# A change to a kernel

A Trainium2 kernel in raw Bass. Each change is traced through the code before it is run; then its result is given, and at the end why.

## The inputs

From the reference program:

~~~python
D_MODEL = 1024
BATCH = 1
SEQ = 512
DEPTH = 2
GRID_W = 64
CTX_LEN = 256
N_MIXERS = 2
N_A_LAYERS = (DEPTH + 1) // 2
N_B_LAYERS = DEPTH // 2
CHUNK = 64
EPS = 1e-6
N_MOD = 6
A_HEADS = 8
A_DK = D_MODEL // 16
A_DV = D_MODEL // 8
A_PROJ = 2 * A_HEADS * A_DK + 2 * A_HEADS * A_DV + 4 * A_HEADS
CONV_W = 5
B_HEADS = 8
B_DK = D_MODEL // B_HEADS
B_DV = D_MODEL // B_HEADS
B_PROJ = 2 * B_HEADS * B_DK + 2 * B_HEADS * B_DV
ROPE_BASE = 10000.0
N_EXPERTS = 16
EXPERT_FF = D_MODEL
CAPACITY_FACTOR = 2
DEPTH_2 = 1
MIX_WIDTH = D_MODEL
DA_HEADS = 4
DA_QK_DIM = 64
DA_V_DIM = 2 * DA_QK_DIM
DA_WIDTH = DA_HEADS * DA_V_DIM
GLA_HEADS = 4
GLA_V_DIM = 64
GLA_K_DIM = GLA_V_DIM // 2
GLA_WIDTH = GLA_HEADS * GLA_V_DIM
GLA_GATE_RANK = 16
GLA_GATE_NORM = 16.0
GLA_CHUNK = 64
POOL_WINDOWS = (2, 4, 8, 16)
POOL_GROUPS = 4
POOL_WIDTH = MIX_WIDTH - DA_WIDTH - GLA_WIDTH
POOL_GROUP_DIM = POOL_WIDTH // POOL_GROUPS
DA_Q_COLS = DA_HEADS * 2 * DA_QK_DIM
DA_V_COLS = DA_WIDTH
def setup_inputs(seed=0):
    out = dict(first_inputs(seed))
    for name, value in second_inputs(seed + 1).items():
        if name != "x":
            out[name + "_2"] = value
    return out
def setup_inputs(seed=0):
    import zlib
    import numpy as np
    out = dict(_drawn_inputs(seed))
    spreads = {}
    factors = {'norm_mix_g': 4.553,
     'norm_ffn_g': 4.888,
     'mlstm_conv_b': 8.0,
     'mlstm_igate_b': 8.0,
     'mlstm_head_norm_g': 5.833,
     'ret_group_norm_g': 8.0,
     'lambda_vecs_2': 5.166,
     'gla_gate_b_2': 5.596}
    for name, (base, spread) in spreads.items():
        noise = np.random.default_rng([zlib.crc32(name.encode()), seed]).standard_normal(out[name].shape)
        drawn = base * np.exp(spread * noise) if base else spread * noise
        out[name] = jnp.asarray(drawn.astype(out[name].dtype))
    for name, factor in factors.items():
        out[name] = (out[name] * factor).astype(out[name].dtype)
    return out
~~~

## The kernel

This version passes the check below. Parts that the changes do not touch are left out, as marked.

~~~python
from contextlib import ExitStack
import numpy as np
import concourse.bass as bass
from concourse import mybir
F32 = mybir.dt.float32
U32 = mybir.dt.uint32
ACT = mybir.ActivationFunctionType
ALU = mybir.AluOpType
AX_X = mybir.AxisListType.X
P = 128
D = 1024
KT = D // P
LAT, CTX = 512, 256
TOK = LAT + CTX
LT, CT = LAT // P, CTX // P
TT = LT + CT
# ... lines 17 to 20 left out
A_DK, DV = 64, 128
CONV_W = 5
EXPERTS = 16
CAP_LAT, CAP_CTX = 2 * LAT // EXPERTS, 2 * CTX // EXPERTS
GROUP = 32
# ... lines 26 to 44 left out
BOTH = ((0, LAT), (LAT, TOK))
LATENT = ((0, LAT),)
# ... lines 47 to 64 left out
class Steps:
    def __init__(self, eng, sem, at=0):
        self.eng, self.sem, self.at = eng, sem, at
    def __call__(self, ins):
        self.at += 1
        ins.then_inc(self.sem, 1)
        self.eng.wait_ge(self.sem, self.at)
class Kept:
    def __init__(self, nc, ctx):
        sb = lambda n, s: ctx.enter_context(nc.sbuf_tensor(n, s, F32))
        self.x = sb("x_feat", [P, KT, TOK])
        self.h = sb("h_feat", [P, KT, TOK])
        self.sumsq = sb("sumsq", [P, TOK])
        self.total = sb("total", [P, TT, 2])
        self.vec = sb("vec", [P, VEC_N, 1])
        self.mod = sb("mod", [P, DEPTH, 2, N_MOD * KT, 1])
        self.gain = sb("gain", [P, DEPTH, 2, 2, KT, 1])
        self.cond = sb("cond", [P, KT, 32])
        self.ident = sb("ident", [P, P])
        self.ones = sb("ones", [P, P])
    def col(self, name, n=0):
        return self.vec[:, VEC_AT[name] + n, :]
# ... lines 87 to 89 left out
def square_sums(ctx, nc, K, name, parts, ready, sq=None, pairs=False):
    if sq is None:
        sq = ctx.enter_context(nc.sbuf_tensor(f"{name}_sq", [P, 2, TOK], F32))
    def squares(act, sig, c=None):
# ... lines 94 to 104 left out
        step = Steps(pool, sig["sq_summed"])
# ... lines 106 to 117 left out
        for w, _, _ in layers:
# ... lines 119 to 121 left out
        self.sig = Signals(nc, name)
# ... lines 123 to 126 left out
        layer = max(n for n in range(len(self.layers)) if self.first[n] <= g)
# ... lines 128 to 131 left out
        _, kt, cols = self.layers[self.at]
        return self.slots[:, (self.first[self.at] + c) % self.SLOTS, 0:kt * cols].rearrange("p (k n) -> p k n", k=kt)
    def fill(self, sp, free, limit=None):
# ... lines 135 to 141 left out
    def wait(self, eng, c):
        g = self.first[self.at] + c
        eng.wait_ge(self.landed[g % self.SLOTS], 16 * (g // self.SLOTS + 1))
# ... lines 145 to 150 left out
        sb = lambda n, s: ctx.enter_context(nc.sbuf_tensor(f"{name}_{n}", s, F32))
        pb = lambda n, s: ctx.enter_context(nc.psum_tensor(f"{name}_{n}", s, F32))
        self.K, self.dram, self.sig, self.parts = K, dram, sig, parts
        self.w = sb("ada_w", [P, KT, D])
        self.row = sb("ada_row", [P, D // 4])
        self.ps, self.ps_t = pb("ada_ps", [P, 512]), pb("ada_pst", [P, 512])
    def products(self, pe, n, landed):
        sig = self.sig
# ... lines 159 to 173 left out
        sig, K = self.sig, self.K
        layer, part = self.parts[n]
        dve.wait_ge(sig["ada_turned"], n + 1)
        turned = self.ps_t[:, 0:2 * P].rearrange("p (b c r) -> p c b r", b=2, c=4)
        at = VEC_AT["ada_b"] + layer * 48 + part * KT
        bias = K.vec[:, at:at + KT, 0].rearrange("p (c b) -> p c b", b=2)
# ... lines 180 to 191 left out
class SideModulations(Modulations):
    PIECES = 4
    def __init__(self, nc, ctx, K, dram, sig, name, parts, room=None, blocks=None):
        sb = lambda n, s: ctx.enter_context(nc.sbuf_tensor(f"{name}_{n}", s, F32))
        self.K, self.dram, self.sig, self.parts = K, dram, sig, parts
        self.w = (sb("ada_w", [P, 2, D])[:] if room is None else room).rearrange("p q (c n) -> p q c n", c=4) \
            if blocks is None else blocks
        self.row = sb("ada_row", [P, D // 4])
        self.bank = bank = ctx.enter_context(nc.psum_tensor(f"{name}_ada_ps", [P, 512], F32))
        self.ps, self.ps_t = bank[:, 0:256], bank[:, 256:512]
# ... lines 202 to 204 left out
        layer, part = self.parts[m // self.PIECES]
# ... lines 206 to 208 left out
        sig = self.sig
# ... lines 210 to 230 left out
        self.K, self.dram, self.sig, self.rooms = K, dram, Signals(nc, "late"), (sixth, last)
# ... lines 232 to 238 left out
        self.row, self.ps, self.ps_t = row, bank[:, 0:256], bank[:, 256:512]
    def tensor(self, pe):
        sig = self.sig
        for n, (a, b) in enumerate(self.CUTS):
            pe.wait_ge(sig[f"landed_{n}"], 16)
            for k in range(a, b):
                for c in range(4):
                    mm = pe.matmul(self.ps[32 * c:32 * c + 32, :], self.K.cond[:, k], self.tile(k)[:, c * 256:(c + 1) * 256],
                                   start=(k == 0), stop=(k == KT - 1), skip_group_check=True)
        mm.then_inc(sig["product"], 1)
        pe.wait_ge(sig["row"], 1)
        for b in range(2):
            mm = pe.transpose(self.ps_t[:, b * P:(b + 1) * P], self.row[:, b * P:(b + 1) * P], self.K.ident[:])
        mm.then_inc(sig["turned"], 1)
    def keep_row(self, dve):
        dve.wait_ge(self.sig["product"], 1)
        dve.tensor_copy(self.row[:], self.ps).then_inc(self.sig["row"], 1)
    def finish(self, dve):
        K = self.K
        dve.wait_ge(self.sig["turned"], 1)
        turned = self.ps_t.rearrange("p (b c r) -> p c b r", b=2, c=4)
        bias = K.cols("ada_b", KT).rearrange("p (c b) -> p c b", b=2)
# ... lines 261 to 264 left out
    sig = Signals(nc, "first")
# ... lines 266 to 268 left out
        ps_c = ctx.enter_context(nc.psum_tensor("first_psc", [P, 512], F32))
        root = K.total[:, 0:TT, 0]
# ... lines 271 to 273 left out
            def _(sp):
                sp.dma_start(K.vec[:, :, 0], dram["vec"]).then_inc(sig["vec"], 16)
                for n, (a, b) in enumerate(halves):
                    sp.dma_start(K.x[:, a:b], dram["x"][:, a:b]).then_inc(sig[f"x_{n}"], 16)
                sp.dma_start(K.ident[:], dram["ident"]).then_inc(sig["ident"], 16)
                for n, (a, b) in enumerate(halves):
                    sp.dma_start(mods.w[:, a:b], dram["ada_w"][0, 1][:, a:b]).then_inc(sig[f"w_{n}"], 16)
                prefetch(sp)
            @block.scalar
            def _(act):
                act.wait_ge(sig["vec"], 16)
                act.wait_ge(sig["cleared"], 1)
                for r, who in enumerate(("c", "c_ctx")):
                    ins = act.activation(K.cond[:, :, r], K.cols(who, KT), ACT.Silu)
                ins.then_inc(sig["cond"], 1)
                for k in range(KT):
                    if k % 4 == 0:
                        act.wait_ge(sig[f"x_{k // 4}"], 16)
                    act.activation(K.h[:, k], K.x[:, k], ACT.Square).then_inc(sig["squared"], 1)
                act.wait_ge(sig["summed"], 1)
                act.activation(K.sumsq[:], ps_q[:, 0:TOK], ACT.Copy).then_inc(sig["kept"], 1)
                act.wait_ge(sig["columns"], 1)
                act.activation(root, ps_c[:, 0:TT], ACT.Sqrt, bias=K.col("eps"), scale=1.0 / (32 * D)).then_inc(sig["root"], 1)
            @block.gpsimd
            def _(pool):
                pool.memset(K.ones[:], 1.0).then_inc(sig["ones"], 1)
# ... lines 300 to 317 left out
            def _(dve):
                dve.memset(K.cond[:], 0.0).then_inc(sig["cleared"], 1)
                dve.wait_ge(sig["vec"], 16)
                dve.wait_ge(sig["root"], 1)
                dve.reciprocal(root, root)
                mods.evacuate(dve, 0)
    sig.release()
def dense(nc, K, dram, name, feed, rhs, segments, evacuate, by_token=0, engine="vector", beside=None, limit=None, between=None):
    _, kt, cols = feed.layers[feed.at]
    chunks = feed.chunks()
    per_chunk = by_token or cols // P
    sig = Signals(nc, name)
# ... lines 330 to 332 left out
        work = beside.get(which, (None, None))[when]
# ... lines 334 to 339 left out
        ps = ctx.enter_context(nc.psum_tensor(f"{name}_ps", [P, 2, 1024], F32))
        with nc.Block() as block:
            @block.sync
            def _(sp):
                other(sp, "sync", 0)
                feed.fill(sp, 0, limit)
                for c in range(chunks):
                    if feed.asked < (limit or feed.first[-1]):
                        sp.wait_ge(tile_done, (c + 1) * per_chunk)
                        feed.fill(sp, c + 1, limit)
                other(sp, "sync", 1)
            @block.gpsimd
            def _(pool):
                other(pool, "gpsimd", 0)
                other(pool, "gpsimd", 1)
# ... lines 355 to 391 left out
                def _(act):
                    other(act, "scalar", 0)
# ... lines 394 to 396 left out
                def _(dve):
                    other(dve, "vector", 0)
                    other(dve, "vector", 1)
    feed.done()
    sig.release()
def seven(nc, K, dram, name, feed, rhs, sums, evacuate, make=True, by_token=False, mods=(), room=None, on_scalar=None,
          after=None, beside=None, limit=None, norm=None):
    _, kt, cols = feed.layers[feed.at]
    pair = by_token or cols == P
    half, hk = rhs.shape[2] // 2, kt // 2
    width = cols if pair else cols // 2
    groups = feed.chunks() // (2 if pair else 1)
# ... lines 409 to 411 left out
    sig = Signals(nc, name)
# ... lines 413 to 429 left out
        S = ctx.enter_context(nc.sbuf_tensor(f"{name}_s", [P, 2, 3, hk, width], F32))
        keep = ctx.enter_context(nc.sbuf_tensor(f"{name}_keep", [P, 4, N], F32))
        first, fifth, U, V = (keep[:, n] for n in range(4))
        ps = ctx.enter_context(nc.psum_tensor(f"{name}_ps", [P, 7, 512], F32))
        side = SideModulations(nc, ctx, K, dram, sig, name, mods, room) if mods else None
        bank = lambda c, n: ps[:, 6 if n == 3 else 3 * (c % 2) + n, 0:N]
# ... lines 436 to 441 left out
            def _(sp):
                if "sync" in beside:
                    beside["sync"](sp, sig)
                feed.fill(sp, 0, limit)
                if side:
                    side.load(sp, 0)
                for c, (g, t) in enumerate(items):
                    for at in range(7):
                        m = piece_after.get((c, at))
                        if m is not None and m + 1 < 4 * len(mods):
                            side.load(sp, m + 1)
                    if t == per - 1 and feed.asked < (limit or feed.first[-1]):
                        sp.wait_ge(sig["product"], 7 * (c + 1))
                        feed.fill(sp, (g + 1) * (2 if pair else 1), limit)
            @block.gpsimd
            def _(pool):
                if "gpsimd" in beside:
                    beside["gpsimd"](pool, sig)
# ... lines 460 to 601 left out
    for room, n, half in rooms:
# ... lines 603 to 622 left out
class Norm:
    def __init__(self, K, segments, gain, shift, given=False, late=None):
        self.K, self.segments, self.gain, self.shift, self.given, self.late = K, segments, gain, shift, given, late
        self.tiles = segments[-1][1] // P
    def begin(self, nc, ctx, sig, name, ps, columns):
        self.sig, self.ps, self.columns = sig, ps, columns
        sb = lambda n, s: ctx.enter_context(nc.sbuf_tensor(f"{name}_{n}", s, F32))
        self.root = sb("norm_root", [P, TT])
        self.diag = self.K.sumsq[:].rearrange("p (t i) -> p t i", i=P)
    def wait(self, eng, k):
        eng.wait_ge(self.sig["normed"], k + 1)
    def tensor(self, pe):
        K, sig = self.K, self.sig
        if not self.given:
            for t in range(self.tiles):
                mm = pe.matmul(self.columns[:, t:t + 1], K.sumsq[:, t * P:(t + 1) * P], K.ones[:, 0:1], start=True, stop=True)
            mm.then_inc(sig["norm_summed"], 1)
        pe.wait_ge(sig["norm_diag"], 1)
        for a, b in self.segments:
            mm = pe.matmul(self.ps[:, a:b], K.ones[:], self.K.sumsq[:, a:b], start=True, stop=True)
        mm.then_inc(sig["norm_spread"], 1)
        if self.late:
            self.late.tensor(pe)
    def scalar(self, act, meanwhile=None):
        K, sig = self.K, self.sig
        if not self.given:
            act.wait_ge(sig["norm_summed"], 1)
            act.activation(self.root[:, 0:self.tiles], self.columns[:, 0:self.tiles], ACT.Sqrt, bias=K.col("eps"),
                           scale=1.0 / D).then_inc(sig["norm_root"], 1)
# ... lines 652 to 661 left out
    def vector(self, dve):
        K, sig, n = self.K, self.sig, self.tiles
        inverse = K.total[:, 0:n, 0]
# ... lines 665 to 672 left out
        for k in range(KT):
# ... lines 674 to 676 left out
            ins.then_inc(sig["scaled" if self.shift else "normed"], 1)
# ... lines 678 to 681 left out
class DoubleNorm:
    def __init__(self, K, once):
        self.K, self.once = K, once
    def begin(self, nc, ctx, sig, name, ps, columns):
        self.sig, self.ps = sig, ps
        sb = lambda n, s: ctx.enter_context(nc.sbuf_tensor(f"{name}_{n}", s, F32))
        self.mean, self.s, self.gains = sb("norm_mean", [P, LT]), sb("norm_s", [P, LT]), sb("norm_gains", [P, KT, 1])
        self.diag = sb("norm_diag", [P, 2, LT, P])
    def wait(self, eng, k):
        eng.wait_ge(self.sig["normed"], k + 1)
    def tensor(self, pe):
        for n in range(2):
            pe.wait_ge(self.sig["norm_diag"], n + 1)
            pe.matmul(self.ps[:, n * LAT:(n + 1) * LAT], self.K.ones[:], self.diag[:, n].rearrange("p t i -> p (t i)"),
                      start=True, stop=True).then_inc(self.sig["norm_spread"], 1)
    def scalar(self, act):
        K, sig = self.K, self.sig
        act.wait_ge(sig["norm_mean"], 1)
        act.activation(self.s[:], self.mean[:], ACT.Sqrt, bias=K.col("eps"), scale=1.0 / D).then_inc(sig["norm_root"], 1)
        act.wait_ge(sig["norm_spread"], 2)
        act.activation(self.once[:], self.ps[:, LAT:2 * LAT], ACT.Copy).then_inc(sig["once"], 1)
    def vector(self, dve):
        K, sig = self.K, self.sig
        step = Steps(dve, sig["norm_dve"])
        r = K.total[:, 0:LT, 0]
        spread = lambda col: (K.ident[:].unsqueeze(1).to_broadcast([P, LT, P]), col.unsqueeze(2).to_broadcast([P, LT, P]))
# ... lines 708 to 713 left out
        dve.tensor_tensor(self.diag[:, 0], *spread(self.s[:]), ALU.mult).then_inc(sig["norm_diag"], 1)
        dve.tensor_tensor(self.diag[:, 1], *spread(r), ALU.mult).then_inc(sig["norm_diag"], 1)
# ... lines 716 to 720 left out
def modulated_norm(K, layer, part, segments, given=False, late=None):
    return Norm(K, segments, lambda r, k: K.gain[:, layer, part, r, k, :],
                lambda r, k: K.mod[:, layer, r, 3 * part * KT + k, :], given, late)
# ... lines 724 to 743 left out
    steps(dve.tensor_tensor(out, s, y, ALU.subtract))
def log_sigmoid_on_scalar(act, sig, key, y):
    act.wait_ge(sig[key + "_abs"], 1)
# ... lines 747 to 783 stand in the diff
                        sp.dma_start(by_rows("acc")[:, tt], zero[:]).then_inc(sig["zeroed"], 16)
                prefetch(sp)
                sp.wait_ge(sig["h_turned"], 2 * nt)
                prefetch_into_h(sp)
                if zero is not None:
# ... lines 789 to 882 stand in the diff
    both = nt == TT
    ns = CAP_LAT + (CAP_CTX if both else 0)
    G = ns // GROUP
    name = f"moe{layer}"
    streams = [(0, LT, 0, CAP_LAT)] + ([(LT, TT, CAP_LAT, ns)] if both else [])
    h_rows = dram[f"h_rows{layer}"]
    QUARTER = D // 4
    GATE, UP, DOWN = 0, 1, 2
    LAST, LATE = EXPERTS - 1, EXPERTS - 2
# ... lines 892 to 900 left out
    with ExitStack() as ctx:
        sb = lambda n, s, t=F32: ctx.enter_context(nc.sbuf_tensor(f"{name}_{n}", s, t))
        rows_id = sb("rows_id", [P, G, EXPERTS], U32)
        gates = sb("gates", [P, G, EXPERTS, 1])
        place = sb("place", [P, G, EXPERTS, 1])
        SLOTS = 12 if both else 14
        ring = sb("ring", [P, SLOTS, 2, D])
        sig = Signals(nc, name)
        flat_h = K.h[:].rearrange("p k t -> p (k t)")
        guests = [flat_h[:, n * 2 * D:(n + 1) * 2 * D].rearrange("p (m d) -> p m d", m=2) for n in range(3)]
        if not both:
            guests.append(K.x[:, :, LAT:TOK].rearrange("p (m q) c -> p m q c", m=2))
# ... lines 913 to 918 stand in the diff
            return ring[:, slot(n)] if slot(n) < SLOTS else guests[slot(n) - SLOTS]
        def has_landed(pe, n):
            pe.wait_ge(landed[slot(n)], 16 if n < AHEAD else 16 * ((n - AHEAD) // SLOTS + 2))
        def load_chunk(sp, n):
            chunk, to = dram[f"experts{layer}"][source[n]], home(n)
            if len(to.shape) == 4:
# ... lines 925 to 940 stand in the diff
            count = sbs("count", [P, LAT])
            alone_y = sbs("alone_y", [P, 2, G, QUARTER])
            last_y = alone_y[:, LAST % 2]
            onehot = sbs("onehot", [P, 2, G, LAT])
            sq = ring[:, 0:2].rearrange("p s m d -> p (s m d)").rearrange("p (n t) -> p n t", t=LAT)
            table = sbs("table", [P, 1])
            weigh = sbs("weigh", [P, KT, GROUP])
            ps = sub.enter_context(nc.psum_tensor(f"{name}_ps", [P, 8, 512], F32))
            sums_by_token = ps[:, 6, 0:GROUP * nt].rearrange("p (t n) -> p t n", n=GROUP)
            kept_sums = sbs("kept_sums", [P, len(streams) * P])
# ... lines 951 to 955 left out
            def product(pe, e, part, chunks=range(4), groups=range(G)):
                for c in chunks:
# ... lines 958 to 962 left out
                    for m in range(2):
                        k = 2 * c + m
                        for g in groups:
                            turned = hid_t[:, g] if part == DOWN else xs[:, e % 2, g]
# ... lines 967 to 972 left out
            units = [(r, dt) for r in range(len(streams)) for j in range(2) for dt in range(j, KT, 2)]
# ... lines 974 to 977 left out
            ROUND = len(units) // 4
            batches = [range(b, b + 4) for b in range(0, len(units), 4)]
            span = lambda u: (streams[units[u][0]][1] - streams[units[u][0]][0]) * P
            with nc.Block() as block:
                @block.sync
                def _(sp):
                    sp.dma_start(count[:], dram["count"]).then_inc(sig["count"], 16)
                    for n in range(AHEAD, len(source)):
                        last_user = n - AHEAD if n < AHEAD + SLOTS else n - SLOTS
                        sp.wait_ge(sig["w_used"], last_user + 1)
# ... lines 988 to 999 stand in the diff
                            pool.wait_ge(sig["added"], 16 * G * e)
                        acc = dram[f"acc{layer}"]
# ... lines 1002 to 1011 stand in the diff
                def _(pe):
                    def add_alone(e, batch):
                        at = ROUND * ALONE.index(e) + batch[0] // 4
                        if at >= 1:
                            pe.wait_ge(sig["alone_summed"], 4 * at)
                        if both:
                            for u in batch:
                                r, dt = units[u]
                                t0, t1, _, _ = streams[r]
# ... lines 1021 to 1025 left out
                    def spread_result(batch, result, which, place, begin, done):
                        r = units[batch[0]][0]
                        groups = range(streams[r][2] // GROUP, streams[r][3] // GROUP)
# ... lines 1029 to 1042 left out
                    def token_sums(batch):
                        for u in batch:
                            r, dt = units[u]
                            t0, t1, _, _ = streams[r]
# ... lines 1047 to 1055 left out
                    for e in range(LAST):
# ... lines 1057 to 1059 left out
                        if not both and e >= 1:
                            pe.wait_ge(sig["onehot"], G * e)
                            pe.wait_ge(sig["y"], e)
                            add_alone(e - 1, batches[0])
                        pe.wait_ge(sig["xs"], G + e + 1)
# ... lines 1065 to 1076 left out
                    pe.wait_ge(sig["onehot"], G * (2 if both else LAST))
                    pe.wait_ge(sig["y"], LAST)
                    pe.wait_ge(sig["silu"], EXPERTS)
                    add_alone(LATE, batches[0])
                    pe.wait_ge(sig["hid_t"], EXPERTS)
# ... lines 1082 to 1085 left out
                    pe.wait_ge(sig["onehot"], G * (2 if both else EXPERTS))
                    pe.wait_ge(sig["alone_summed"], len(units) * len(ALONE))
                    pe.wait_ge(sig["last_y"], len(streams))
# ... lines 1089 to 1099 left out
                def _(act):
# ... lines 1101 to 1109 left out
                    for e in range(LAST):
                        gate(e + 1)
                        if not both:
                            act.wait_ge(sig["w_used"], used_up(e, DOWN))
                            act.activation(alone_y[:, e % 2].rearrange("p g c -> p (g c)"), lat_ps(DOWN),
                                           ACT.Copy).then_inc(sig["y"], 1)
                    if both:
                        act.wait_ge(sig["added"], 16 * G * LATE)
# ... lines 1118 to 1120 left out
                    act.activation(last_y[:, 0:2].rearrange("p g c -> p (g c)"), lat_ps(DOWN), ACT.Copy).then_inc(sig["last_y"], 1)
                    for u, (r, dt) in enumerate(units):
                        t0, t1, _, _ = streams[r]
# ... lines 1124 to 1126 left out
                        act.activation(sq[:, u % 8, 0:span(u)], K.x[:, dt, t0 * P:t1 * P], ACT.Square).then_inc(sig["squared"], 1)
                    act.activation(table[:], K.col("eps"), ACT.Sqrt)
                    act.wait_ge(sig["sq_summed"], len(units))
# ... lines 1130 to 1135 left out
                    act.activation(K.total[:, 0:nt, 0], sums_by_token[:, :, 0], ACT.Sqrt, bias=K.col("eps"),
                                   scale=1.0 / D).then_inc(sig["root"], 1)
                @block.vector
                def _(dve):
# ... lines 1140 to 1143 left out
                    def add(u, where):
                        r, dt = units[u]
                        t0, t1, _, _ = streams[r]
                        xv = K.x[:, dt, t0 * P:t1 * P]
                        return dve.scalar_tensor_tensor(xv, ps[:, where, 0:span(u)], K.mod[:, layer, r, 5 * KT + dt, :], xv,
                                                        ALU.mult, ALU.add)
                    def add_alone(e, batch):
                        at = len(units) * ALONE.index(e)
                        if batch[0] == 0 and at:
                            dve.wait_ge(sig["alone_summed"], at)
# ... lines 1154 to 1165 stand in the diff
                                      rows[:].rearrange("p g c -> p (g c)")).then_inc(sig["xs"], 1)
                    turn_first()
                    dve.memset(weigh[:], 1.0).then_inc(sig["weigh"], 1)
                    if not both:
# ... lines 1170 to 1177 left out
                    for e in range(EXPERTS):
# ... lines 1179 to 1200 left out
                        elif e < LATE:
                            dve.wait_ge(sig["w_used"], used_up(e, DOWN))
                            if e >= 1:
                                dve.wait_ge(sig["added"], 16 * G * e)
# ... lines 1205 to 1213 left out
                    for u in range(len(units)):
                        dve.wait_ge(sig["turned"], u + 1)
                        if u == 0:
                            dve.wait_ge(sig["alone_summed"], len(units) * len(ALONE))
                        add(u, bank(u)).then_inc(sig["summed"], 1)
                    dve.wait_ge(sig["root"], 1)
# ... lines 1220 to 1223 left out
ORDER = ([4, 5, 0, 1, 2, 3], [5, 4, 3, 2, 1, 0])
def in_sequence(t, d, seg):
    rows = slice(32 * d, 32 * d + HEADS)
# ... lines 1227 to 1229 left out
def mlstm_gates(nc, ctx, K, dram, w, landed, gate_rows, gate_tok, v, chunks):
    R = 32 + HEADS
    sb = lambda n, s: ctx.enter_context(nc.sbuf_tensor(f"gates_{n}", s, F32))
# ... lines 1233 to 1236 left out
    ps = ctx.enter_context(nc.psum_tensor("gates_ps", [P, 1024], F32))
    ps_t = ctx.enter_context(nc.psum_tensor("gates_pst", [P, 2, 512], F32))
    turned = [ps_t[:, n, 0:m * TT * R].rearrange("p (u r) -> p u r", r=R) for n, m in ((0, 2), (1, 1))]
# ... lines 1240 to 1250 left out
        for n, u, rows in ((0, 0, gate_rows[:, 0]), (0, 1, gate_rows[:, 2]), (1, 0, weights[:, 1])):
# ... lines 1252 to 1263 left out
        step = Steps(dve, sig["dve"])
# ... lines 1265 to 1269 left out
        for kind, (t, bias) in enumerate(((ig, "ig_b"), (fg, "fg_b"))):
# ... lines 1271 to 1276 left out
        F, g, G = ya, yb, yc
# ... lines 1278 to 1297 left out
        dve.sem_inc(sig["rows"], 1)
# ... lines 1299 to 1330 left out
    top = dram["top_scratch"].tensor
# ... lines 1332 to 1335 left out
    sig = chunks["sig"]
# ... lines 1337 to 1339 left out
        ins = dve.tensor_tensor(e, e, chunks["mask"][:, d].unsqueeze(1).to_broadcast([P, TT, P]), ALU.add)
# ... lines 1341 to 1825 left out
                def _(sp):
                    for t, n in ((later, "later"), (sooner, "sooner"), (once, "once"), (ctx_f, "ctx_f"), (ctx_b, "ctx_b")):
                        sp.dma_start(t, dram[n]).then_inc(sig["tables"], 16)
                    for m in range(2 * HEADS):
                        side.load(sp, m)
# ... lines 1831 to 1968 left out
def hybrid_mixers(nc, K, dram, feed, f, v, mixed, T, sig):
    H, C, PAD = DA_HEADS, GLA_CHUNK, 16
    N, W, NB = LAT // C, GLA_HEADS * GLA_DV, 5 * P
    units = [(h, i) for h in range(H) for i in (range(LT) if h < H - 1 else reversed(range(LT)))]
    NUM = len(units)
# ... lines 1974 to 1998 left out
            def _(sp):
                sp.wait_ge(sig["by_dist"], 1)
                sp.dma_start(dram["bias_scratch"], T["by_dist"]).then_inc(sig["stored"], 16)
                sp.wait_ge(sig["stored"], 16)
                for h in range(H):
                    src = bass.AP(dram["bias_scratch"].tensor, h * NB, [[1, P], [1, LAT]])
                    sp.dma_start(T["slanted"][:, h], src).then_inc(sig[f"slanted_{h}"], 16)
                feed.fill(sp, 0)
                for c in range(3):
                    if feed.asked < feed.first[-1]:
                        sp.wait_ge(sig["hv"], LT * (c + 1))
                        feed.fill(sp, c + 1)
# ... lines 2011 to 2545 left out
def constants():
# ... lines 2547 to 2555 left out
    where = np.where(p[:, None] < 64, (t // 64)[None, :], (t % 64)[None, :]).astype(f)
# ... lines 2557 to 2580 left out
    out["heads"] = (p[:, None] // GLA_DK == np.arange(256)[None, :] // GLA_DV).astype(f)
    r, upper = p % 32, (p >= 64).astype(int)
    spread = np.zeros((P, 4, 32), f)
    back = np.zeros((P, 3, P), f)
    spread[p, 0, upper] = spread[p, 1, 2 + upper] = spread[p, 3, 1 + upper] = 1.0 / 64
    spread[:, 2, 0] = 1.0 / 128
    back[:, 0] = (r == 0)[:, None]
# ... lines 2588 to 2593 stand in the diff
    out["share"] = share
    return out
def by_channel(v):
# ... lines 2597 to 2655 left out
def kernel(**inputs):
# ... lines 2657 to 2661 left out
    for layer in range(DEPTH):
        for n in ("h_rows", "acc") if layer == 0 else ("h_rows",):
            dram[f"{n}{layer}"] = nc.dram_tensor(f"{n}{layer}", (4 * (TOK if layer == 0 else LAT), D // 4), F32).ap()
# ... lines 2665 to 2672 left out
~~~

## The check

Each version is built for the chip and then run in the instruction-level simulator with its race detector on. The run must end, and the outputs must be finite and agree with the reference within bounds. A version can fail by a data race, a semaphore race, a deadlock, NaN or inf, wrong values, a read of memory that it has not written, or a refusal by the build. The simulator fills memory that was never written with NaN and refuses most reads of bytes that still belong to an earlier tile.

## Change 1, to the kernel above

~~~diff
--- before.py
+++ after.py
@@ -747,37 +747,53 @@
     act.activation(y, y, ACT.Exp, scale=-1.0).then_inc(sig[key + "_exp"], 1)
     act.wait_ge(sig[key + "_exp"], 1)
     act.activation(y, y, ACT.Ln, bias=1.0).then_inc(sig[key + "_log"], 1)
-def route(nc, K, dram, layer, nt, streams, router, router_landed, ids, norm, prefetch, prefetch_into_h):
+COPIES, HELD = 4, 6
+def route(nc, K, dram, layer, nt, streams, router, router_landed, sorting, sorting_landed, ids, shift_rows, first_gather,
+          prefetch, prefetch_into_h):
     name = f"route{layer}"
     T = nt * P
     sig = Signals(nc, name)
     with ExitStack() as ctx:
         sb = lambda n, s, t=F32: ctx.enter_context(nc.sbuf_tensor(f"{name}_{n}", s, t))
         logits_t = sb("logits_t", [EXPERTS, T])
+        scaled = sb("scaled", [P, len(streams), KT, EXPERTS])
+        offset = sb("offset", [EXPERTS, 2])
         aff = sb("aff", [P, nt, EXPERTS])
-        top, total = sb("top", [P, nt]), sb("total", [P, nt])
-        R = EXPERTS if len(streams) == 1 else 32 + EXPERTS
+        root, top, total = sb("root", [P, nt]), sb("top", [P, nt]), sb("total", [P, nt])
+        copies = [(t1 - t0, COPIES) if r == 0 else (t1 - t0, COPIES // 2) for r, (t0, t1, _, _) in enumerate(streams)]
+        first_row = [EXPERTS * sum(n for _, n in copies[:r]) for r in range(len(copies) + 1)]
+        R = first_row[-1]
+        G = sum(n for _, n in copies) // 2
         shares = sb("shares", [P, LT, R])
         work = sb("work", [R, LAT])
-        best = sb("best", [R, CAP_LAT])
-        found = sb("found", [R, CAP_LAT], U32)
-        place = sb("place", [R, CAP_LAT])
-        lists = sb("lists", [R, 2, 2, 4, GROUP])
+        best, keys = sb("best", [R, 2 * 8]), sb("keys", [R, 8])
+        found = sb("found", [R, 2 * 8], U32)
+        place = sb("place", [R, 2 * 8])
+        lists = sb("lists", [R, 2, 4, 2, 2 * 8])
+        held, low, own = (sorting[0:R, a:b] for a, b in ((0, HELD), (HELD, HELD + 2), (HELD + 2, HELD + 2 + G * EXPERTS)))
         h_tok = sb("h_tok", [P, nt, D])
         zero = sb("zero", [P, D]) if len(streams) == 2 else None
         table = sb("table", [P, 1])
         pb = lambda n, s: ctx.enter_context(nc.psum_tensor(f"{name}_{n}", s, F32))
         ps_t = pb("pst", [P, 4, 512])
-        ps_l = pb("psl", [P, 512])
+        ps_l, ps_c = pb("psl", [P, 512]), pb("psc", [P, 512])
         ps_a = pb("psa", [P, 1024])
         by_tok = ps_l[:, 0:nt * EXPERTS].rearrange("p (t e) -> p t e", e=EXPERTS)
-        turned = ps_l[:, 0:4 * R].rearrange("p (n g e) -> p n g e", g=2, e=R)
+        turned = [ps[:, 0:G * EXPERTS].rearrange("p (g e) -> p g e", e=EXPERTS) for ps in (ps_l, ps_a[:, 512:])]
+        offsets = ps_l[:, 96:96 + EXPERTS * len(streams)].rearrange("p (r e) -> p r e", e=EXPERTS)
+        columns = ps_c[:, 0:nt]
+        offset_ps = ps_a[0:EXPERTS, 512:512 + len(streams)]
+        rows_ps = ps_a[:, 512:512 + 256 * len(streams)].rearrange("p (r n) -> p r n", r=len(streams))
         by_rows = lambda n: dram[n + str(layer)].rearrange("(t p a) c -> p t (a c)", p=P, a=4)
-        homes = [(slice(0, 2), slice(0, 2), slice(0, EXPERTS)), (slice(2, 3), slice(0, 1), slice(32, 32 + EXPERTS))][:len(streams)]
-        norm.begin(nc, ctx, sig, name, ps_t[:, 0:2].rearrange("p b n -> p (b n)"), ps_l)
-        with nc.Block() as block:
+        homes = (slice(0, 2), slice(2, 3))[:len(streams)]
+        stream_of = lambda tt: 0 if tt < LT else 1
+        shift = lambda r, k: K.mod[:, layer, r, 3 * KT + k, :]
+        units = [(tt, half) for tt in range(nt) for half in range(2)]
+        with nc.Block(no_gpsimd_drain=True) as block:
             @block.sync
             def _(sp):
+                sp.dma_start(router[:], dram["router"][layer]).then_inc(router_landed, 16)
+                sp.dma_start(sorting[:], dram["sorting"]).then_inc(sorting_landed, 16)
                 if zero is not None:
                     sp.wait_ge(sig["zero"], 1)
                     for tt in range(nt):
@@ -789,94 +805,147 @@
                     sp.wait_ge(sig["zeroed"], 16 * nt)
             @block.tensor
             def _(pe):
-                norm.tensor(pe)
+                for tt in range(nt):
+                    mm = pe.matmul(columns[:, tt:tt + 1], K.sumsq[:, tt * P:(tt + 1) * P], K.ones[:, 0:1], start=True, stop=True)
+                mm.then_inc(sig["columns"], 1)
                 pe.wait_ge(router_landed, 16)
+                for r in range(len(streams)):
+                    for k in range(KT):
+                        mm = pe.matmul(offset_ps[:, r:r + 1], router[:, k], shift(r, k), start=(k == 0), stop=(k == KT - 1))
+                mm.then_inc(sig["offset"], 1)
+                pe.wait_ge(sig["scaled"], len(streams))
                 for k in range(KT):
-                    norm.wait(pe, k)
                     for g in range(nt // 2):
-                        mm = pe.matmul(ps_a[32 * g:32 * g + EXPERTS, 0:2 * P], router[:, k], K.h[:, k, 2 * g * P:2 * (g + 1) * P],
-                                       start=(k == 0), stop=(k == KT - 1))
+                        mm = pe.matmul(ps_a[32 * g:32 * g + EXPERTS, 0:2 * P], scaled[:, stream_of(2 * g), k],
+                                       K.x[:, k, 2 * g * P:2 * (g + 1) * P], start=(k == 0), stop=(k == KT - 1))
                 mm.then_inc(sig["logits"], 1)
-                def turn_h(u):
-                    if u >= 4:
-                        pe.wait_ge(sig["h_copied"], u - 3)
-                    for q in range(4):
-                        k = (u % 2) * 4 + q
-                        mm = pe.transpose(ps_t[:, u % 4, q * P:(q + 1) * P],
-                                          K.h[:, k, (u // 2) * P:(u // 2 + 1) * P], K.ident[:])
-                    mm.then_inc(sig["h_turned"], 1)
-                turn_h(0)
-                turn_h(1)
+                pe.wait_ge(sig["offset_out"], 1)
+                for r in range(len(streams)):
+                    mm = pe.matmul(offsets[:, r], offset[:, r:r + 1].to_broadcast([EXPERTS, P]), K.ident[0:EXPERTS, 0:EXPERTS],
+                                   start=True, stop=True)
                 pe.wait_ge(sig["logits_out"], 1)
                 for tt in range(nt):
                     mm = pe.transpose(by_tok[:, tt], logits_t[:, tt * P:(tt + 1) * P], K.ident[0:EXPERTS, 0:EXPERTS])
                 mm.then_inc(sig["by_tok"], 1)
-                for u in range(2, 2 * nt):
-                    turn_h(u)
+                for r in range(len(streams)):
+                    for k in range(KT):
+                        q, half = k // 2, k % 2
+                        mm = pe.matmul(rows_ps[32 * q:32 * q + 32, r, half * P:(half + 1) * P], shift(r, k).to_broadcast([P, 32]),
+                                       K.ident[:], start=True, stop=True)
+                mm.then_inc(sig["rows"], 1)
+                def turn_h(u):
+                    tt, half = units[u]
+                    pe.wait_ge(sig["gained"], 4 * half + 4)
+                    if u >= 4:
+                        pe.wait_ge(sig["h_copied"], u - 3)
+                    for q in range(4):
+                        mm = pe.transpose(ps_t[:, u % 4, q * P:(q + 1) * P],
+                                          K.h[:, 4 * half + q, tt * P:(tt + 1) * P], K.ident[:])
+                    mm.then_inc(sig["h_turned"], 1)
+                turn_h(0)
                 pe.wait_ge(sig["aff"], 1)
                 for tt in range(LT):
                     mm = pe.transpose(ps_a[0:R, tt * P:(tt + 1) * P], shares[:, tt], K.ident[:])
                 mm.then_inc(sig["aff_turned"], 1)
-                pe.wait_ge(sig["lists"], 2)
+                for u in range(1, 2 * nt):
+                    turn_h(u)
                 for n in range(2):
-                    for g in range(2):
-                        mm = pe.transpose(turned[:, n, g], lists[:, n, g].rearrange("e q t -> e (q t)"), K.ident[0:R, 0:R])
-                mm.then_inc(sig["turned"], 1)
+                    pe.wait_ge(sig["lists"], n + 1)
+                    mm = pe.matmul(turned[n].rearrange("p g e -> p (g e)"),
+                                   lists[:, n].rearrange("e q h t -> e (q h t)"), own, start=True, stop=True)
+                    mm.then_inc(sig["turned"], 1)
             @block.scalar
             def _(act):
-                norm.scalar(act, lambda: act.activation(table[:], K.col("eps"), ACT.Exp))
-                for u in range(2 * nt):
-                    act.wait_ge(sig["h_turned"], u + 1)
-                    act.activation(h_tok[:, u // 2, (u % 2) * 512:(u % 2 + 1) * 512], ps_t[:, u % 4],
-                                   ACT.Copy).then_inc(sig["h_copied"], 1)
-                    if u % 2:
-                        act.wait_ge(sig["h_copied"], u + 1)
-                        act.dma_start(by_rows("h_rows")[:, u // 2], h_tok[:, u // 2]).then_inc(sig["h_stored"], 16)
-                    if u == 2:
+                def gain(k):
+                    for r, (t0, t1, _, _) in enumerate(streams):
+                        ins = act.activation(K.h[:, k, t0 * P:t1 * P], K.x[:, k, t0 * P:t1 * P], ACT.Copy,
+                                             scale=K.gain[:, layer, 1, r, k, :])
+                    ins.then_inc(sig["gained"], 1)
+                act.wait_ge(sig["columns"], 1)
+                act.activation(root[:], columns, ACT.Sqrt, bias=K.col("eps"), scale=1.0 / D).then_inc(sig["root"], 1)
+                act.activation(table[:], K.col("eps"), ACT.Exp)
+                for k in range(KT):
+                    gain(k)
+                    if k == 3:
                         act.wait_ge(sig["shifted"], 1)
                         act.activation(aff[:], aff[:], ACT.Exp).then_inc(sig["exp"], 1)
-                act.wait_ge(sig["h_stored"], 16 * nt)
+                act.wait_ge(sig["inverse"], 1)
+                for u, (tt, half) in enumerate(units):
+                    act.wait_ge(sig["h_turned"], u + 1)
+                    act.activation(h_tok[:, tt, half * 512:(half + 1) * 512], ps_t[:, u % 4], ACT.Copy,
+                                   scale=root[:, tt:tt + 1]).then_inc(sig["h_copied"], 1)
+                    if half:
+                        act.wait_ge(sig["h_copied"], u + 1)
+                        act.dma_start(by_rows("h_rows")[:, tt], h_tok[:, tt]).then_inc(sig["h_stored"], 16)
+            @block.gpsimd
+            def _(pool):
+                pool.wait_ge(sig["h_stored"], 16 * nt)
+                pool.wait_ge(sig["ids"], len(streams))
+                first_gather(pool)
             @block.vector
             def _(dve):
                 step = Steps(dve, sig["dve"])
                 if zero is not None:
                     dve.memset(zero[:], 0.0).then_inc(sig["zero"], 1)
                 dve.memset(shares[:], -1.0).then_inc(sig["shares_clear"], 1)
-                norm.vector(dve)
+                dve.wait_ge(router_landed, 16)
+                for r in range(len(streams)):
+                    dve.tensor_tensor(scaled[:, r], router[:], K.gain[:, layer, 1, r].to_broadcast([P, KT, EXPERTS]),
+                                      ALU.mult).then_inc(sig["scaled"], 1)
+                dve.wait_ge(sig["root"], 1)
+                dve.reciprocal(root[:], root[:]).then_inc(sig["inverse"], 1)
+                dve.wait_ge(sig["offset"], 1)
+                dve.tensor_copy(offset[:, 0:len(streams)], offset_ps).then_inc(sig["offset_out"], 1)
                 dve.wait_ge(sig["logits"], 1)
                 for g in range(nt // 2):
                     ins = dve.tensor_copy(logits_t[:, 2 * g * P:2 * (g + 1) * P], ps_a[32 * g:32 * g + EXPERTS, 0:2 * P])
                 ins.then_inc(sig["logits_out"], 1)
                 dve.wait_ge(sig["by_tok"], 1)
-                step(dve.tensor_reduce(top[:], by_tok, AX_X, ALU.max))
-                dve.tensor_tensor(aff[:], by_tok, top[:].unsqueeze(2).to_broadcast([P, nt, EXPERTS]),
+                dve.wait_ge(sig["inverse"], 1)
+                step(dve.tensor_tensor(aff[:], by_tok, root[:].unsqueeze(2).to_broadcast([P, nt, EXPERTS]), ALU.mult))
+                for r, (t0, t1, _, _) in enumerate(streams):
+                    ins = dve.tensor_tensor(aff[:, t0:t1], aff[:, t0:t1],
+                                            offsets[:, r].unsqueeze(1).to_broadcast([P, t1 - t0, EXPERTS]), ALU.add)
+                step(ins)
+                step(dve.tensor_reduce(top[:], aff[:], AX_X, ALU.max))
+                dve.tensor_tensor(aff[:], aff[:], top[:].unsqueeze(2).to_broadcast([P, nt, EXPERTS]),
                                   ALU.subtract).then_inc(sig["shifted"], 1)
                 dve.wait_ge(sig["exp"], 1)
                 step(dve.tensor_reduce(total[:], aff[:], AX_X, ALU.add))
                 step(dve.reciprocal(total[:], total[:]))
                 dve.wait_ge(sig["shares_clear"], 1)
                 for r, (t0, t1, _, _) in enumerate(streams):
-                    ins = dve.tensor_tensor(shares[:, 0:t1 - t0, 32 * r:32 * r + EXPERTS], aff[:, t0:t1],
-                                            total[:, t0:t1].unsqueeze(2).to_broadcast([P, t1 - t0, EXPERTS]), ALU.mult)
+                    n, g = copies[r]
+                    ins = dve.tensor_tensor(shares[:, 0:n, first_row[r]:first_row[r + 1]].rearrange("p t (g e) -> p t g e", g=g),
+                                            aff[:, t0:t1].unsqueeze(2).to_broadcast([P, n, g, EXPERTS]),
+                                            total[:, t0:t1].unsqueeze(2).unsqueeze(3).to_broadcast([P, n, g, EXPERTS]), ALU.mult)
                 ins.then_inc(sig["aff"], 1)
+                dve.wait_ge(sig["rows"], 1)
+                dve.tensor_copy(shift_rows[:], rows_ps)
                 dve.wait_ge(sig["aff_turned"], 1)
                 step(dve.tensor_copy(work[:], ps_a[0:R, 0:LAT]))
-                for s in range(0, CAP_LAT, 8):
-                    step(dve.max(best[:, s:s + 8], work[:]))
-                    step(dve.max_index(found[:, s:s + 8], best[:, s:s + 8], work[:]))
-                    if s + 8 < CAP_LAT:
-                        step(dve.match_replace(work[:], best[:, s:s + 8], work[:], -1.0))
-                four = lambda row: (row[:].rearrange("e (g t) -> e g t", t=GROUP).unsqueeze(2)
-                                    .to_broadcast([R, 2, 4, GROUP]))
-                dve.tensor_copy(lists[:, 1], four(best)).then_inc(sig["lists"], 1)
+                dve.wait_ge(sorting_landed, 16)
+                for r in range(HELD):
+                    step(dve.max(best[:, 0:8], work[:]))
+                    step(dve.tensor_scalar(keys[:], best[:, 0:8], held[:, r:r + 1], None, ALU.max))
+                    step(dve.match_replace(work[:], keys[:], work[:], -1.0))
+                step(dve.max(best[:, 0:8], work[:]))
+                step(dve.max_index(found[:, 0:8], best[:, 0:8], work[:]))
+                step(dve.match_replace(work[:], best[:, 0:8], work[:], -1.0))
+                step(dve.max(best[:, 8:16], work[:]))
+                step(dve.max_index(found[:, 8:16], best[:, 8:16], work[:]))
+                spread = lambda row: row[:].unsqueeze(1).unsqueeze(1).to_broadcast([R, 4, 2, 16])
+                mine = low.unsqueeze(1).unsqueeze(3).to_broadcast([R, 4, 2, 16])
                 step(dve.tensor_copy(place[:], found[:]))
-                dve.tensor_copy(lists[:, 0], four(place)).then_inc(sig["lists"], 1)
+                dve.tensor_tensor(lists[:, 0], spread(place), mine, ALU.mult).then_inc(sig["lists"], 1)
+                dve.tensor_tensor(lists[:, 1], spread(best), mine, ALU.mult).then_inc(sig["lists"], 1)
                 dve.wait_ge(sig["turned"], 1)
-                for r, (groups, g, e) in enumerate(homes):
-                    dve.tensor_scalar(ids["rows"][:, groups], turned[:, 0, g, e], 4.0, K.col("quarter", r), ALU.mult, ALU.add)
-                for groups, g, e in homes:
-                    dve.tensor_copy(ids["place"][:, groups, :, 0], turned[:, 0, g, e])
-                    dve.tensor_copy(ids["gates"][:, groups, :, 0], turned[:, 1, g, e])
+                for r, groups in enumerate(homes):
+                    dve.tensor_scalar(ids["rows"][:, groups], turned[0][:, groups], 4.0, K.col("quarter", r), ALU.mult,
+                                      ALU.add).then_inc(sig["ids"], 1)
+                dve.tensor_copy(ids["place"][:, :, :, 0], turned[0])
+                dve.wait_ge(sig["turned"], 2)
+                dve.tensor_copy(ids["gates"][:, :, :, 0], turned[1])
     sig.release()
 def experts_stage(nc, K, dram, layer, segments):
     nt = LT if len(segments) == 1 else TT
@@ -913,6 +982,7 @@
         AHEAD = SLOTS + len(guests)
         landed = [sig[f"w_landed_{s}"] for s in range(AHEAD)]
         router = sb("router", [P, KT, EXPERTS])
+        sorting = sb("sorting", [96, HELD + 2 + 3 * EXPERTS])
         def slot(n):
             return n if n < AHEAD else (n - AHEAD) % SLOTS
         def home(n):
@@ -925,16 +995,22 @@
                 to, chunk = to.rearrange("p m q c -> p (m q) c"), chunk.rearrange("p m (q c) -> p (m q) c", q=4)
             sp.dma_start(to, chunk).then_inc(landed[slot(n)], 16)
         def first_expert(sp):
-            sp.dma_start(router[:], dram["router"][layer]).then_inc(sig["router"], 16)
             for n in range(SLOTS):
                 load_chunk(sp, n)
-        route(nc, K, dram, layer, nt, streams, router, sig["router"],
+        rows = sb("rows", [P, G, QUARTER])
+        shift_rows = sb("shift_rows", [P, len(streams), QUARTER])
+        def gather(pool, e):
+            for g in range(G):
+                landing = sig[f"first_rows_{g}"] if e == 0 else sig["gathered"]
+                pool.indirect_dma_start(out=rows[:, g], out_offset=None, in_=h_rows,
+                                        in_offset=bass.IndirectOffsetOnAxis(rows_id[:, g, e:e + 1], 0)
+                                        ).then_inc(landing, 16)
+        route(nc, K, dram, layer, nt, streams, router, sig["router"], sorting, sig["sorting"],
               {"rows": rows_id, "gates": gates, "place": place},
-              modulated_norm(K, layer, 1, segments), first_expert,
+              shift_rows, lambda pool: gather(pool, 0), first_expert,
               lambda sp: [load_chunk(sp, n) for n in range(SLOTS, AHEAD)])
         with ExitStack() as sub:
             sbs = lambda n, s: sub.enter_context(nc.sbuf_tensor(f"{name}_{n}", s, F32))
-            rows = sbs("rows", [P, G, QUARTER])
             xs = sbs("xs", [P, 2, G, QUARTER])
             silu, hid, hid_t = sbs("silu", [P, G, QUARTER]), sbs("hid", [P, G, QUARTER]), sbs("hid_t", [P, G, QUARTER])
             y = sbs("y", [P, G, QUARTER])
@@ -988,12 +1064,6 @@
                         load_chunk(sp, n)
                 @block.gpsimd
                 def _(pool):
-                    def gather(e):
-                        for g in range(G):
-                            landing = sig[f"first_rows_{g}"] if e == 0 else sig["gathered"]
-                            pool.indirect_dma_start(out=rows[:, g], out_offset=None, in_=h_rows,
-                                                    in_offset=bass.IndirectOffsetOnAxis(rows_id[:, g, e:e + 1], 0)
-                                                    ).then_inc(landing, 16)
                     def add_up(e):
                         pool.wait_ge(sig["y"], e + 1)
                         if e >= 1:
@@ -1002,10 +1072,9 @@
                         for g in range(G):
                             pool.indirect_dma_start(out=acc, out_offset=bass.IndirectOffsetOnAxis(rows_id[:, g, e:e + 1], 0),
                                                     in_=y[:, g], in_offset=None, compute_op=ALU.add).then_inc(sig["added"], 16)
-                    gather(0)
                     for e in range(LAST):
                         pool.wait_ge(sig["xs"], G + e)
-                        gather(e + 1)
+                        gather(pool, e + 1)
                         if both and e >= 1:
                             add_up(e - 1)
                 @block.tensor
@@ -1154,12 +1223,19 @@
                         for u in batch:
                             dve.wait_ge(sig["alone_turned"], at + u + 1)
                             add(u, room(u)).then_inc(sig["alone_summed"], 1)
+                    step = Steps(dve, sig["shifted"])
+                    def shift_and_wait(to, by):
+                        step(dve.tensor_tensor(to, to, by, ALU.add))
                     def turn_first():
                         for g in range(G):
                             dve.wait_ge(sig[f"first_rows_{g}"], 16)
+                            shift_and_wait(rows[:, g], shift_rows[:, g // 2])
                             dve.transpose(xs[:, 0, g], rows[:, g]).then_inc(sig["xs"], 1)
                     def turn_rows(e):
                         dve.wait_ge(sig["gathered"], 16 * G * e)
+                        shift_and_wait(rows[:, 0:2], shift_rows[:, 0:1].to_broadcast([P, 2, QUARTER]))
+                        if both:
+                            shift_and_wait(rows[:, 2], shift_rows[:, 1])
                         if e >= 2:
                             dve.wait_ge(sig["w_used"], used_up(e - 2, UP))
                         dve.transpose(xs[:, e % 2].rearrange("p g c -> p (g c)"),
@@ -2588,6 +2664,13 @@
     back[:, 1] = r[:, None] == 1 + upper[None, :]
     back[:, 2] = r[:, None] == 2 + upper[None, :]
     out["spread"], out["back"] = spread, back
+    row = np.arange(96)
+    copy, e = np.where(row < 64, row, row - 64) // EXPERTS, row % EXPERTS
+    sorting = np.zeros((96, HELD + 2 + 3 * EXPERTS), f)
+    sorting[:, 0:HELD] = np.where(np.arange(HELD)[None, :] >= 2 * copy[:, None], 2.0, -1.0)
+    sorting[row, HELD + copy % 2] = 1.0
+    sorting[row, HELD + 2 + EXPERTS * np.where(row < 64, copy // 2, 2) + e] = 1.0
+    out["sorting"] = sorting
     share = np.zeros((P, 2, LAT), f)
     for g, win in enumerate(POOL_WINDOWS):
         share[64 * (g % 2):64 * (g % 2) + 64, g // 2] = 1.0 / np.minimum(t + 1, win)
~~~

### Trace

1. Hunks in order.
   - `route` signature and allocations: new `scaled`, `offset`, `root`, `keys`, `ps_c`. `R` becomes 96 or 64, `lists` is reshaped, and PSUM views `turned`, `offsets`, `offset_ps`, `rows_ps` and `columns` appear. The block takes `no_gpsimd_drain=True`. SP loads `router` and `sorting`.
   - PE, ACT, Pool and DVE bodies of `route`: the norm is folded into the logits and the copies. The sort is split over row copies. The first gather moves into Pool's part.
   - `experts_stage`: `rows` moves to the outer scope, `sorting` and `shift_rows` are new there, `gather` is shared, and the route call changes.
   - Pool of the expert block: the local `gather` and `gather(0)` go.
   - DVE of the expert block: shift additions under `sig["shifted"]`.
   - `constants`: the `sorting` table.

2. PSUM space in `route`: `ps_t` has 4 banks, `ps_l` 1, `ps_c` 1, `ps_a` 2. That is 8, exactly the memory.

3. SBUF, layer 0. Kept tensors are 24576·2 + 3072 + 48 + 768 + 256 + 1024 + 512·2, plus `vec`, about 56 KB. The ring is 12·8192 = 98304. `rows` 3072, `shift_rows` 2048, `sorting` 224, `router` 512 and three id tables 576 bring it near 161000. Route adds `h_tok` 24576, `zero` 4096, `logits_t` 3072, `work` 2048, `shares` 1536, `scaled` 1024, `lists` 1024 and small ones: near 199000. The expert phase adds about 41000 of visible tensors and ends near 202000. In layer 1 the ring is 114688 and the expert phase ends near 203000. The usable space is about 208 KiB, so over 8 KB remain before unseen tensors. Moving `rows` outward does not double it.

4. Bank `ps_a` 1. PE writes `offset_ps` and increments `offset`; DVE copies it and increments `offset_out`. PE waits `offset_out` before `rows_ps`. DVE copies `rows_ps` after `rows`, and PE writes `turned[1]` only after `lists` reaches 2, two DVE products later on a strict FIFO engine. No pair meets there. In bank 0, logits are read before `logits_out`, and share transposes come after `aff`. Transposes end at column 4·128 = 512, so they do not enter bank 1.

5. Bank `ps_l`. `by_tok` takes 0:96 and `offsets` 96:128. Can a start flag damage them? The Trainium skill's PSUM page says a start clears bits, not data, and each of these is one complete matmul. DVE reads them after `by_tok`; `turned[0]` waits for `lists` 1, far later. The two columns of `offset_ps` are closed groups in sequence, so clearing bits for r=1 leaves r=0 data intact. Logit groups stay open together, but at quadrants 0, 1 and 2.

6. Does the queue order deadlock? PE: columns, offset (router), wait scaled 2, logits, wait `offset_out`, wait `logits_out`, by_tok, rows, `turn_h(0)` waiting `gained` 4. ACT makes gains 0 to 3 and only then waits `shifted`, which needs by_tok. PE has already issued by_tok before `turn_h(0)`. Then exp, `aff`, share transposes, and `turn_h(1)` with `gained` 8, which ACT reaches after exp. ACT evacuates after `inverse`. At u=4 PE waits `h_copied` 1; at u=11 it waits 8. DVE waits `rows`, issued before `turn_h(0)`. Lists follow all `turn_h`, and DVE waits on `turned` alone. No cycle.

7. Algebra. The router product uses x·(gain·W), times the inverse root per token, plus W·shift. `offset` is [16,1] broadcast to [16,128] as stationary against a 16×16 identity, so every token partition gets offset[e]. `root` is inverted in place after ACT's increment, and both readers wait `inverse`. `h_tok` is the transposed x·gain scaled by `root[:, tt:tt+1]`, so tokens are partitions: right. The missing shift is `rows_ps`: k gives q=k//2 and half=k%2, placing 256 channels of quarter q at partitions 32q to 32q+31.

8. Sorting by hand. Rows 0:64 are four copies, 64:96 two. `held` is 2.0 when r >= 2·copy. Copy 0 never replaces anything; copy 1 replaces in rounds 0 and 1, 16 values; copy 2 removes 32, copy 3 removes 48. Does a key of 2.0 match something? Shares are at most about 1 and padding is -1, so it matches nothing. Each copy then takes 16 more. Latent total is 64, context 32, equal to both capacities. Context real values number 256, so padding is never reached. Tied values are consumed the same way in every copy.

9. `lists[:, n]` is (4,2,16)=128 columns, masked by `low` so copy parity fills half h. `own` is [R, G·16]: copy//2 selects the group, rows over 64 select group 2. The output partition is 32q+16h+t, so p//32 is still the quarter that `quarter` expects. For layer 1, R=64, G=2 and the slice 8:40 holds groups 0 and 1. Unmasked zeros are finite, so sums are exact single terms. The `sorting` tensor has 96 rows and 56 columns, matching the constant. How `dram` is filled from `constants` stands in left-out lines.

10. Operands. Share products have three free dimensions, matching the three-pattern form of tensor_tensor. Each DVE operation reads at most one PSUM tensor. `held[:, r:r+1]` is a [R,1] scalar. All SBUF pairs start at partition 0. ACT Copy takes a [P,1] scale, which the Trainium skill's ScalarE page gives as a legal pointer operand. `rows_ps` outputs start at 0, 32, 64 and 96.

11. Removed wait: `act.wait_ge(sig["h_stored"], 16 * nt)` went from ACT. Pool now has `pool.wait_ge(sig["h_stored"], 16 * nt)`, the full sum of all stores, plus `ids` at len(streams), before the gather reads DRAM and `rows_id`. The gather may stay in flight past the block. Its target `rows` is in the outer scope, its increments are on the expert signals, and DVE waits `first_rows_{g}` 16. `no_gpsimd_drain` therefore releases nothing the gather uses.

12. Who reads K.h or K.total after the route? `prefetch_into_h` overwrites K.h after `h_turned` 2·nt, past every PE read. K.total is rewritten at the end of the experts. K.sumsq now keeps its sums and nothing printed there needs the diagonal.

13. Expert loop. `turn_first` adds shift 0, 0, 1 for g = 0, 1, 2, waits its step, then transposes. Pool waits `xs` G+e before gather e+1, so at e=0 all three transposes finished. At e=1 `gathered` is 16·G, the additions cover 0:2 and 2, then the transpose; gather 2 waits `xs` G+1. At e=15 `gathered` reaches 16·G·15 from the gather issued at loop index 14. `shift_rows` was written in the preceding block by DVE, with the block end between. Another use of `shifted` or `step` in left-out lines cannot be seen.

14. Weighing. No fault was found. The riskiest access is the gather issued inside `route` and outliving it; the pair of Pool waits and `dve.wait_ge(sig[f"first_rows_{g}"], 16)` close it. Residual risk lies in rounding near a capacity boundary, builder acceptance of broadcast stationaries, and unseen lines. The forecast is a pass.

Verdict before the run: it passes the check (chance of passing: 79 in 100).

### Result

The version passed the check. It also gave the right result on a Trainium2 chip.

## Why change 1 passed

A near version failed with a data race:

~~~text
PsumBankConflict: PSUM bank conflict (core 0): Activation READ(route0_psl) and the earlier PE WRITE(route0_psl) both use PSUM bank 4, partitions 0-31, and nothing orders them: the earlier instruction is PE instruction #1291 and engine Activation is only synchronized with PE instructions through #1280.
Prior Instruction I-3661 :  PE Matmult out=[dt.float32@route0_psl_set+137:[[512, 16], [1, 1]]] in=[dt.float32@mod_set+74:[[192, 128], [1, 1]], dt.float32@moe0_router_set+32:[[128, 128], [1, 16]]] start_tensor_calc=False stop_tensor_calc=False tile_size=(128, 32) tile_position=(0, 0) 
[cut]
~~~

From that version to this one:

~~~diff
--- before.py
+++ after.py
@@ -777,11 +777,11 @@
         pb = lambda n, s: ctx.enter_context(nc.psum_tensor(f"{name}_{n}", s, F32))
         ps_t = pb("pst", [P, 4, 512])
-        ps_l = pb("psl", [P, 512])
+        ps_l, ps_c = pb("psl", [P, 512]), pb("psc", [P, 512])
         ps_a = pb("psa", [P, 1024])
         by_tok = ps_l[:, 0:nt * EXPERTS].rearrange("p (t e) -> p t e", e=EXPERTS)
-        turned = ps_l[:, 0:2 * G * EXPERTS].rearrange("p (n g e) -> p n g e", n=2, e=EXPERTS)
+        turned = [ps[:, 0:G * EXPERTS].rearrange("p (g e) -> p g e", e=EXPERTS) for ps in (ps_l, ps_a[:, 512:])]
         offsets = ps_l[:, 96:96 + EXPERTS * len(streams)].rearrange("p (r e) -> p r e", e=EXPERTS)
-        columns = ps_l[:, 128:128 + nt]
-        offset_ps = ps_l[0:EXPERTS, 136:136 + len(streams)]
+        columns = ps_c[:, 0:nt]
+        offset_ps = ps_a[0:EXPERTS, 512:512 + len(streams)]
         rows_ps = ps_a[:, 512:512 + 256 * len(streams)].rearrange("p (r n) -> p r n", r=len(streams))
         by_rows = lambda n: dram[n + str(layer)].rearrange("(t p a) c -> p t (a c)", p=P, a=4)
@@ -852,5 +852,5 @@
                 for n in range(2):
                     pe.wait_ge(sig["lists"], n + 1)
-                    mm = pe.matmul(turned[:, n].rearrange("p g e -> p (g e)"),
+                    mm = pe.matmul(turned[n].rearrange("p g e -> p (g e)"),
                                    lists[:, n].rearrange("e q h t -> e (q h t)"), own, start=True, stop=True)
                     mm.then_inc(sig["turned"], 1)
@@ -942,9 +942,9 @@
                 dve.wait_ge(sig["turned"], 1)
                 for r, groups in enumerate(homes):
-                    dve.tensor_scalar(ids["rows"][:, groups], turned[:, 0, groups], 4.0, K.col("quarter", r), ALU.mult,
+                    dve.tensor_scalar(ids["rows"][:, groups], turned[0][:, groups], 4.0, K.col("quarter", r), ALU.mult,
                                       ALU.add).then_inc(sig["ids"], 1)
-                dve.tensor_copy(ids["place"][:, :, :, 0], turned[:, 0])
+                dve.tensor_copy(ids["place"][:, :, :, 0], turned[0])
                 dve.wait_ge(sig["turned"], 2)
-                dve.tensor_copy(ids["gates"][:, :, :, 0], turned[:, 1])
+                dve.tensor_copy(ids["gates"][:, :, :, 0], turned[1])
     sig.release()
 def experts_stage(nc, K, dram, layer, segments):
~~~

The easiest place to break was the first PSUM handoff. PE fills `columns` and increments `sig["columns"]`. ACT then reads them in `act.activation(root[:], columns, ACT.Sqrt, ...)`, while PE goes on to the `offset_ps` matmuls after waiting only `router_landed`. Nothing orders those matmuls against ACT's read.

In the near version both lay in `ps_l`: `columns` at 128 onward, `offset_ps` at 136 onward. The message names a PE write at `route0_psl_set+137` with 16 partitions, and `moe0_router_set` and `mod_set` as inputs (the router is the stationary operand of that matmul), which is the r=1 offset column. It also names an Activation read of `route0_psl`, which is this Sqrt: ACT's other PSUM reads in `route` are of `ps_t`. Both use bank 4, partitions 0-31, and columns that differ do not help.

The passing lines are `columns = ps_c[:, 0:nt]`, in a bank that nothing else printed in `route` uses, and `offset_ps = ps_a[0:EXPERTS, 512:512 + len(streams)]`.

The same diff splits `turned`. DVE reads `turned[0]` after `turned` reaches 1, while PE may write the second product. With both in `ps_l` that would be a second unordered pair (not run); now the second product is in `ps_a[:, 512:]`.

The rule is in the message and in the Trainium skill's PSUM page: two engines must be ordered per bank and 32-partition quadrant, not per address.

The trace in hindsight. The forecast was right, but the deciding pair was not tested. Step 2 counts `ps_c` as a bank (4+1+1+2 = 8). Step 4 clears both banks of `ps_a`, and step 5 clears `ps_l`. No step sets ACT's read of `columns` against PE's next `offset_ps` writes, the place where the near version failed. Step 4 does cover `turned[1]` against earlier DVE reads in its bank, but not the reason for the split from `turned[0]`.

Step 8, "Copy 0 never replaces anything": true only of the six `HELD` rounds; afterwards `match_replace(work[:], best[:, 0:8], ...)` removes eight values in every copy, which gives 8+8 = 16.

The run settles the doubts of step 14 on rounding and broadcast stationaries. Steps 3, 9 and 13 leave parts to unseen lines.

To carry over. When a change packs several small matmul results into PSUM, list for each bank and quadrant every engine's read and the next PE write, and require a wait or a block end between them, or separate banks or quadrants, even where the columns are disjoint.
